# A change to a kernel

A Trainium2 kernel in Tile. Each change is traced through the code before it is run; then its result is given, and at the end why.

## The inputs

From the reference program:

~~~python
D_MODEL = 2048
BATCH = 1
SEQ = 256
DEPTH = 1
MEM_LEN = 256
D_FF = 5632
CONV_CH = 1536
CONV_WIDTH = 31
MLA_HEADS = 12
Q_LORA = 512
KV_LORA = 512
QK_NOPE = 128
QK_ROPE = 64
QK_DIM = QK_NOPE + QK_ROPE
V_HEAD = 128
MEM_HEADS = 4
MEM_HEAD_DIM = 256
N_BRANCH = 3
ROPE_THETA = 10000.0
EPS = 1e-6
Q_BLOCK = 128
IN_SIZES = (2 * CONV_CH, Q_LORA, KV_LORA, QK_ROPE, MEM_HEADS * MEM_HEAD_DIM, N_BRANCH * D_MODEL)
IN_COLS = 2 * CONV_CH + Q_LORA + KV_LORA + QK_ROPE + MEM_HEADS * MEM_HEAD_DIM + N_BRANCH * D_MODEL
kernel_name = "hybrid_gated_conformer_mla_memory_layer"
_first_inputs = setup_inputs
~~~

The reference program's inputs, by name, type and shape:

~~~text
x: float32 [1, 256, 2048]
mem: float32 [1, 256, 2048]
positions: int32 [1, 256]
g_ffn1: float32 [1, 2048]
w_ffn1_gu: float32 [1, 2048, 11264]
w_ffn1_down: float32 [1, 5632, 2048]
g_mix: float32 [1, 2048]
w_in: float32 [1, 2048, 11328]
b_gate: float32 [1, 6144]
conv_w: float32 [1, 31, 1536]
conv_b: float32 [1, 1536]
conv_ln_g: float32 [1, 1536]
conv_ln_b: float32 [1, 1536]
w_conv_out: float32 [1, 1536, 2048]
g_q_a: float32 [1, 512]
w_uq: float32 [1, 512, 2304]
g_kv_a: float32 [1, 512]
w_ukv: float32 [1, 512, 3072]
g_qnorm: float32 [1, 192]
g_knorm: float32 [1, 192]
w_mla_out: float32 [1, 1536, 2048]
g_mem: float32 [1, 2048]
w_mem_kv: float32 [1, 2048, 2048]
g_mqnorm: float32 [1, 256]
g_mknorm: float32 [1, 256]
w_mem_out: float32 [1, 1024, 2048]
w_out: float32 [1, 2048, 2048]
g_ffn2: float32 [1, 2048]
w_ffn2_gu: float32 [1, 2048, 11264]
w_ffn2_down: float32 [1, 5632, 2048]
~~~

## The kernel

This version passes the check below. Parts that the changes do not touch are left out, as marked.

~~~python
import heapq
import math
from contextlib import ExitStack
import numpy as np
import concourse.bass as bass
import concourse.tile as tile
from concourse import mybir
from concourse._compat import with_exitstack
from concourse.masks import make_identity
F32 = mybir.dt.float32
F32R = mybir.dt.float32r
I32 = mybir.dt.int32
AF = mybir.ActivationFunctionType
ALU = mybir.AluOpType
AX = mybir.AxisListType
P = 128
D = 2048
S = 256
D_FF = 5632
CONV_CH = 1536
CONV_W = 31
HEADS = 12
QK_NOPE = 128
QK_ROPE = 64
QK_DIM = 192
MEM_HEADS = 4
MEM_HD = 256
LORA = 512
EPS = 1e-6
ROPE_THETA = 10000.0
CB = 512
NCB = D // CB
PAD = CONV_W - 1
IN_CONV = 0
IN_CQ = 2 * CONV_CH
IN_CKV = IN_CQ + LORA
IN_KPE = IN_CKV + LORA
IN_MQ = IN_KPE + QK_ROPE
IN_GATE = IN_MQ + MEM_HEADS * MEM_HD
MASKED = -1.0e30
MAGIC = float(1.5 * 2.0 ** 23)
NB_GEN = 25
PAIRS = D // (2 * P)
HALF = D_FF // (4 * P)
SEVEN = (0, 2, 4)
N7 = len(SEVEN)
FFN_PLACES = [("raw", 8192)] * 3 + [("h", 8192)] * 3 + [("l", 8192)] * 3 + [("t", 6144), ("th", 6144), ("tl", 6144)]
def split_const(value, widths):
    parts, rest = [], value
    for w in widths:
        e = math.floor(math.log2(abs(rest)))
        q = 2.0 ** (e - w + 1)
        part = math.floor(rest / q) * q
        parts.append(float(part))
        rest -= part
    parts.append(float(np.float32(rest)))
    return parts
def inv_freqs():
    return (ROPE_THETA ** (-np.arange(0, QK_ROPE, 2) / QK_ROPE)).astype(np.float32)
class Layer:
    def __init__(self, ctx, tc, d, out):
        self.tc, self.nc, self.d, self.out = tc, tc.nc, d, out
        pool = lambda **kw: ctx.enter_context(tc.tile_pool(**kw))
# ... lines 64 to 68 left out
        self.mp = pool(name="mp", bufs=4, space=bass.MemoryType.PSUM)
        self.n = 0
        self.slots = self.rings = self.place_of_g = None
# ... lines 72 to 76 left out
    def ffn_stage(self):
        names = [t for t, _ in FFN_PLACES]
        order = {t: [i for i, n in enumerate(names) if n == t] for t in dict.fromkeys(names)}
        if self.rings is not None:
            for t, w in (("raw", "raw"), ("h", "wh"), ("l", "wl")):
                last = {i: -1 for i in order[t]}
                for age, j in enumerate(self.rings[w]):
                    if self.where[j] in last:
                        last[self.where[j]] = age
                order[t].sort(key=last.get)
        self.places([n for _, n in FFN_PLACES])
        self.rings, self.place_of_g = order, None
    def mix_stage(self):
        sizes, at, self.where = [], {}, {}
# ... lines 91 to 106 left out
    def places(self, sizes):
        if self.slots is not None:
            self.slots.close()
        self.slots = ExitStack()
        self.pools = [self.slots.enter_context(self.tc.tile_pool(name=self.nm("p"), bufs=1)) for _ in sizes]
    def at(self, i, shape, dt, name):
        return self.pools[i].tile([P] + list(shape), dt, tag="p", name=self.nm(name))
    def slot(self, tag, shape, dt, name=None):
        ring = self.rings[tag]
        i = ring.pop(0)
        ring.append(i)
        return self.at(i, shape, dt, name or tag)
    def gen2(self, at, shape, dt=F32, name="g"):
        return self.at(self.place_of_g[at], shape, dt, name)
    def nm(self, s):
        self.n += 1
        return f"{s}_{self.n}"
    def gen(self, shape, dt=F32, name="g"):
        return self.gp.tile([P] + list(shape), dt, tag="gen", name=self.nm(name))
    def const(self, shape, dt=F32, name="c"):
        n = self.nm(name)
        return self.cst.tile(shape, dt, tag=n, name=n)
    def small(self, shape, name="st"):
        return self.sp.tile([P] + list(shape), F32, tag="small", bufs=24, name=self.nm(name))
    def acc(self):
        return self.accp.tile([P, CB], F32, tag="acc", name=self.nm("acc"))
    def misc(self):
        return self.mp.tile([P, CB], F32, tag="misc", name=self.nm("misc"))
    def junk(self):
        return self.sp.tile([P, CB], F32, tag="junk", bufs=2, name=self.nm("junk"))
    def defer(self, chunks, fn):
        self.n += 1
        heapq.heappush(self.due, (self.clock + chunks, self.n, fn))
    def tick(self, chunks):
        self.clock += chunks
        while self.due and self.due[0][0] <= self.clock:
            heapq.heappop(self.due)[2]()
    def until(self, ready):
        while not ready():
            heapq.heappop(self.due)[2]()
    def flush(self):
        self.until(lambda: not self.due)
    def pinned(self, ins, pin=False):
        return self.tc.keep_in_program_order(ins) if pin or self.pin else ins
    def chunk(self, W, k0, kk, c0, N):
        nc = self.nc
        raw = self.slot("raw", [kk, N], F32)
        nc.sync.dma_start(out=raw, in_=W[k0 * P:(k0 + kk) * P, c0:c0 + N].rearrange("(k p) c -> p k c", p=P))
        wh = self.slot("wh", [kk, N], F32R)
        self.pinned(nc.scalar.copy(wh, raw))
        wl = self.slot("wl", [kk, N], F32R)
        self.pinned(nc.vector.tensor_tensor(out=wl, in0=raw, in1=wh.bitcast(F32), op=ALU.subtract))
        return wh, wl
    def linear(self, W, c0, N, xT, nk, ahead=()):
        nc = self.nc
        ps = [self.acc()[:, :N] for _ in range(2)]
        step = max(2, 1024 // N)
        ahead = list(ahead)
        for k0 in range(0, nk, step):
            kk = min(step, nk - k0)
            wh, wl = ahead.pop(0) if ahead else self.chunk(W, k0, kk, c0, N)
            for j in range(kk):
                kt = k0 + j
                xh, xl = xT(kt)
                st, sp = kt == 0, kt == nk - 1
                for tt in range(2):
                    t = slice(tt * P, tt * P + P)
                    nc.tensor.matmul(ps[tt], xh[:, t], wh[:, j, :], start=st, stop=False)
                    nc.tensor.matmul(ps[tt], xl[:, t], wh[:, j, :], start=False, stop=False)
                    nc.tensor.matmul(ps[tt], xh[:, t], wl[:, j, :], start=False, stop=sp)
            self.tick(kk * N / 1024.0)
        return ps
    def rsqrt_mean(self, ss, n, dim, out=None):
        gp = self.nc.gpsimd
        v = self.small([n], "v")
        gp.tensor_scalar(out=v, in0=ss, scalar1=1.0 / dim, scalar2=EPS, op0=ALU.mult, op1=ALU.add)
        r = self.small([n], "r") if out is None else out
        gp.tensor_tensor(out=r, in0=v, in1=self.mhalf[:, :n], op=ALU.pow)
        return r
    def sumsq(self, acc_ap, src, scale=1.0, pin=False):
        j = self.junk()
        shp = src.shape
        n = 1
        for s in shp[1:]:
            n *= s
        self.pinned(self.nc.scalar.activation(out=j[:, :n], in_=src, func=AF.Square, scale=scale,
                                              accum_out=acc_ap), pin)
    def split_from(self, h, l, src, scale=None):
        nc = self.nc
        if scale is None:
            self.pinned(nc.scalar.copy(h, src))
            self.pinned(nc.vector.tensor_tensor(out=l, in0=src, in1=h.bitcast(F32), op=ALU.subtract))
        else:
            self.pinned(nc.scalar.activation(out=h, in_=src, func=AF.Identity, scale=scale))
            self.pinned(nc.vector.scalar_tensor_tensor(out=l, in0=src, scalar=scale, in1=h.bitcast(F32),
                                                       op0=ALU.mult, op1=ALU.subtract))
    def block_T(self, src, gain, delay=0.0, step=0.0):
        nc = self.nc
        t = {"left": 2}
        def piece(j0):
            if j0 == 0:
                t["h"] = self.gen([4, S], F32R, "tH")
                t["l"] = self.gen([4, S], F32R, "tL")
            h, l = t["h"], t["l"]
            ps = self.misc().rearrange("p (j t) -> p j t", j=2)
            for j in range(2):
                for tt in range(2):
                    nc.tensor.transpose(ps[:, j, tt * P:(tt + 1) * P],
                                        src[:, tt, (j0 + j) * P:(j0 + j + 1) * P], self.ident)
            g0 = gain(j0)
            if g0 is None or isinstance(g0, float):
                self.split_from(h[:, j0:j0 + 2, :], l[:, j0:j0 + 2, :], ps, g0)
            else:
                for j in range(2):
                    self.split_from(h[:, j0 + j, :], l[:, j0 + j, :], ps[:, j, :], gain(j0 + j))
            t["left"] -= 1
        for i in range(2):
            if delay + i * step > 0:
                self.defer(delay + i * step, lambda i=i: piece(2 * i))
            else:
                piece(2 * i)
        return t
    def xT_fn(self, blocks):
        def get(kt):
            t = blocks[kt // 4]
            self.until(lambda: t["left"] < 2 - kt % 4 // 2)
            return t["h"][:, kt % 4, :], t["l"][:, kt % 4, :]
        return get
    def stats(self, xs, dim, delay, step=1.0, pin=False, t=None):
        t = {} if t is None else t
        ss = self.small([2, len(xs)], "ss")
        def one(c):
            for tt in range(2):
                self.sumsq(ss[:, tt, c:c + 1], xs[c][:, tt], pin=pin)
        def last():
            t["r"] = self.finish_stats(ss, dim)
        for c in range(len(xs)):
            self.defer(delay + step * c, lambda c=c: one(c))
        self.defer(delay + step * len(xs), last)
        return t
    def get(self, t, key="r"):
        self.until(lambda: key in t)
        return t[key]
    def setup(self):
        nc, d = self.nc, self.d
        self.ident = self.const([P, P], name="ident")
        make_identity(nc, self.ident)
        self.mhalf = self.const([P, 16], name="mhalf")
        nc.gpsimd.memset(self.mhalf, -0.5)
    def load_gains(self, rows, name, eng):
        st, total, spans = self.load_rows(rows, eng)
        return self.turn_rows(st, total, spans, name)
    def load_rows(self, rows, eng):
        total = sum(r.shape[0] // P for r in rows)
        st = self.gen([CB], F32, "rows")
        o, spans = 0, []
        for r in rows:
            n = r.shape[0] // P
            eng.dma_start(out=st[o:o + n, :P], in_=r.rearrange("(n p) -> n p", p=P))
            spans.append((o, n))
            o += n
        return st, total, spans
    def turn_rows(self, st, total, spans, name):
        nc = self.nc
        ps = self.misc()
        self.pinned(nc.tensor.transpose(ps[:, :total], st[:total, :P], self.ident[:total, :total]), name == "gains")
        cols = self.const([P, total], name=name)
        nc.scalar.copy(cols, ps[:, :total])
        return [cols[:, a:a + n] for a, n in spans]
    def load_mixer(self):
        nc, d = self.nc, self.d
        self.rows = self.load_rows(
            [d["g_mix"], d["g_ffn2"], d["conv_ln_g"], d["conv_ln_b"], d["conv_b"], d["g_q_a"],
             d["g_kv_a"], d["g_qnorm"][0:P], d["g_knorm"][0:P], d["g_mqnorm"], d["g_mknorm"]], nc.gpsimd)
        self.taps = []
        for b in range(3):
            st = self.gen([CB], F32, "taps")
            nc.gpsimd.dma_start(out=st[:CONV_W, :], in_=d["conv_w"][:, b * CB:(b + 1) * CB])
            self.taps.append(st)
    def setup_mixer(self):
        nc, d = self.nc, self.d
        (self.g_mix, self.g_ffn2, self.ln_g, self.ln_b, self.cv_b, self.g_q_a, self.g_kv_a,
         gqn, gkn, gmq, gmk) = self.turn_rows(*self.rows, "gains")
        self.g_nope = self.const([P, 1], name="g_nope")
        nc.vector.tensor_tensor(out=self.g_nope, in0=gqn, in1=gkn, op=ALU.mult)
# ... lines 292 to 302 left out
        self.mask = self.const([P, S], name="mask")
        nc.gpsimd.memset(self.mask, 0.0)
        nc.gpsimd.affine_select(out=self.mask, in_=self.mask, compare_op=ALU.is_ge, fill=MASKED, base=P,
                                pattern=[[-1, S]], channel_multiplier=1)
        self.ones = self.const([P, P], name="ones")
        nc.gpsimd.memset(self.ones, 1.0)
        self.eps = self.const([P, 1], name="eps")
        nc.gpsimd.memset(self.eps, EPS)
        self.rope_tables()
    def rope_tables(self):
# ... lines 313 to 316 left out
        for i, f in enumerate(inv_freqs()):
            nc.gpsimd.memset(invf[:, i:i + 1], float(f))
        pi_ = self.const([P, 2], I32, name="posi")
        nc.gpsimd.dma_start(out=pi_, in_=d["positions"].rearrange("(t p) -> p t", p=P),
                            )
        pf = self.const([P, 2], name="posf")
        self.pinned(v.tensor_copy(pf, pi_), True)
        W = self.gen([16, 2, H2], F32, "rope")
# ... lines 325 to 328 left out
        TWO_PI = 2.0 * math.pi
        BIG = 4096.0 * TWO_PI
        def nearest(out, src, per):
            v.tensor_scalar(out=fl(out), in0=fl(src), scalar1=1.0 / per, scalar2=MAGIC, op0=ALU.mult, op1=ALU.add)
            v.tensor_scalar(out=fl(out), in0=fl(out), scalar1=MAGIC, scalar2=None, op0=ALU.subtract)
        def sub(acc, n, c):
            v.scalar_tensor_tensor(out=fl(acc), in0=fl(n), scalar=-c, in1=fl(acc), op0=ALU.mult, op1=ALU.add)
# ... lines 336 to 352 left out
        LIM = 3.1415925
# ... lines 354 to 360 left out
        for nmq in ("g_qnorm", "g_knorm"):
            g = self.const([P, QK_ROPE], name="gr")
            nc.gpsimd.dma_start(out=g, in_=d[nmq][P:QK_DIM].partition_broadcast(P))
            C = self.const([P, 2, QK_ROPE], name="ropeC")
            Sn = self.const([P, 2, QK_ROPE], name="ropeS")
            for half in range(2):
                hs_ = slice(half * H2, (half + 1) * H2)
                ho_ = slice((1 - half) * H2, (2 - half) * H2)
                v.tensor_tensor(out=C[:, :, hs_], in0=cs, in1=g[:, hs_].unsqueeze(1).to_broadcast([P, 2, H2]),
                                op=ALU.mult)
# ... lines 371 to 374 left out
    def pair_chunk(self, W3, pr, cs, seven, step=4):
        nc = self.nc
        ka = slice(2 * pr * P, (2 * pr + 1) * P)
        kb = slice((2 * pr + 1) * P, (2 * pr + 2) * P)
        raw = self.slot("raw", [4, CB], F32)
        def split(src, tags, n, step):
            h = self.slot(tags[0], [n, CB], F32R)
            l = self.slot(tags[1], [n, CB], F32R)
            for o in range(0, n, step):
                r = slice(o, o + step)
                self.pinned(nc.scalar.copy(h[:, r], src[:, r]))
                self.pinned(nc.vector.tensor_tensor(out=l[:, r], in0=src[:, r], in1=h[:, r].bitcast(F32),
                                                    op=ALU.subtract))
            return [(h[:, i], l[:, i]) for i in range(n)]
        if not seven:
            for i, k in enumerate((ka, kb)):
                if step == 1:
                    for g in range(2):
                        self.pinned(nc.sync.dma_start(out=raw[:, 2 * i + g], in_=W3[k, g, cs]), self.pin_dma)
                else:
                    self.pinned(nc.sync.dma_start(out=raw[:, 2 * i:2 * i + 2], in_=W3[k, :, cs]), self.pin_dma)
            return split(raw, "hl", 4, step)
        nc.sync.dma_start(out=raw[:, 0:2], in_=W3[ka, :, cs])
        nc.sync.dma_start(out=raw[:, 2], in_=W3[kb, 1, cs])
        nc.sync.dma_start(out=raw[:, 3], in_=W3[kb, 0, cs])
        t = self.slot("t", [3, CB], F32)
        add = lambda o, x, y: nc.vector.tensor_tensor(out=o, in0=x, in1=y, op=ALU.add)
        add(t[:, 0:2], raw[:, 0:2], raw[:, 1:3])
        add(raw[:, 1], t[:, 0], raw[:, 2])
        add(t[:, 2], raw[:, 1], raw[:, 3])
        b11, t2, b22, b21 = split(raw, "hl", 4, 4)
        t1, t3, t4 = split(t, ("th", "tl"), 3, 3)
        return b11, t2, t1, t3, b21, t4, b22
    def mul(self, ps, x, w, st, sp):
        nc = self.nc
        (xh, xl), (wh, wl) = x, w
        nc.tensor.matmul(ps, xh, wh, start=st, stop=False)
        nc.tensor.matmul(ps, xl, wh, start=False, stop=False)
        nc.tensor.matmul(ps, xh, wl, start=False, stop=sp)
    def seven_forms(self, x, e):
        v = self.nc.vector
        v.tensor_tensor(out=e[:, 0:2], in0=x[:, 1:3], in1=x[:, 0:2], op=ALU.subtract)
        v.tensor_tensor(out=e[:, 2], in0=e[:, 1], in1=x[:, 0], op=ALU.add)
        v.tensor_tensor(out=x[:, 1], in0=x[:, 3], in1=e[:, 2], op=ALU.subtract)
        h = self.gen([7, P], F32R, "xsH")
        l = self.gen([7, P], F32R, "xsL")
        self.split_from(h[:, 0:4], l[:, 0:4], x)
        self.split_from(h[:, 4:7], l[:, 4:7], e)
        f = [(h[:, i], l[:, i]) for i in range(7)]
        return dict(a11=f[0], s3=f[1], a22=f[2], a12=f[3], s7=f[4], s5=f[5], s6=f[6])
    def eight_forms(self, x):
        hl = self.gen([2, 4, P], F32R, "xN")
        self.split_from(hl[:, 0], hl[:, 1], x)
        f = [(hl[:, 0, i], hl[:, 1, i]) for i in range(4)]
        return [[f[0], f[1]], [f[3], f[2]]]
    def pair_forms(self, xn, pr, g, seven):
        nc = self.nc
        ps = self.misc().rearrange("p (j t) -> p j t", j=4)
        o = 2 * (pr % 2)
        for j, (k, tt) in enumerate(((0, 0), (0, 1), (1, 1), (1, 0))):
            nc.tensor.transpose(ps[:, j], xn[:, tt, (o + k) * P:(o + k + 1) * P], self.ident)
        x = self.gen([7, P], F32, "xf")
        for k in range(2):
            nc.scalar.activation(out=x[:, 2 * k:2 * k + 2], in_=ps[:, 2 * k:2 * k + 2], func=AF.Identity,
                                 scale=g[:, 2 * pr + k:2 * pr + k + 1])
        return self.seven_forms(x[:, 0:4], x[:, 4:7]) if seven else self.eight_forms(x[:, 0:4])
    def quad(self, n8, n7, rest=None):
        return dict(F=[self.acc() for _ in range(4)], Q=None, E=None, begun=set(),
                    left=[n8 + n7] * 3 + [n8], done7=0, rest=rest)
    def put(self, q, i, x, w, last):
        self.mul(q["F"][i], x, w, i not in q["begun"], last)
        q["begun"].add(i)
    def eight(self, q, w, f, last=False):
        left = q["left"]
        for i in range(4):
            left[i] -= 1
        todo = [(2 * g + tt, k, g, tt) for k in range(2) for g in range(2) for tt in range(2)]
        for i, k, g, tt in sorted(todo) if last else todo:
            self.put(q, i, f[k][tt], w[2 * k + g], k == 1 and left[i] == 0)
    def seven(self, q, w, f):
        b11, t2, t1, t3, b21, t4, b22 = w
        if q["Q"] is None:
            q["Q"] = [self.misc() for _ in range(4)]
        st = q["done7"] == 0
        q["done7"] += 1
        for i, x, y in ((2, "s5", t1), (3, "s7", t3), (0, "a11", b11), (1, "s6", t2)):
            self.mul(q["Q"][i], f[x], y, st, q["done7"] == N7)
        for i, x, y in ((1, "a22", t4), (0, "a12", b21), (2, "s3", b22)):
            q["left"][i] -= 1
            self.put(q, i, f[x], y, q["left"][i] == 0)
        if q["done7"] == N7:
            self.remainders(q)
            q["done7"], q["Q"] = 0, None
            if q["rest"] is not None:
                q["rest"](q["E"])
    def remainders(self, q):
        nc, v = self.nc, self.nc.vector
        p1, q6, p5, p7 = q["Q"]
        q["E"] = e = [self.gen([2, CB], F32, "E") for _ in range(2)]
        nc.scalar.copy(e[0][:, 0], p1)
        v.tensor_tensor(out=e[0][:, 1], in0=q6, in1=e[0][:, 0], op=ALU.subtract)
        v.tensor_tensor(out=e[1][:, 0], in0=e[0][:, 1], in1=p5, op=ALU.subtract)
        v.scalar_tensor_tensor(out=e[0][:, 1], in0=e[0][:, 1], scalar=-1.0, in1=p7, op0=ALU.mult, op1=ALU.subtract)
        v.tensor_tensor(out=e[1][:, 1], in0=e[1][:, 0], in1=p7, op=ALU.add)
    def run_pairs(self, units, end=None):
        def chunk(n):
            _, pr, seven, _, W3, cs, _, _ = units[n]
            self.begun += 1
            return self.pair_chunk(W3, pr, cs, seven, 1 if self.begun == 1 else 2 if self.begun < 7 else 4)
        w = chunk(0)
        for n, (q, pr, seven, forms, W3, cs, last, after) in enumerate(units):
            q, f = q(), forms(pr)
            if n + 1 < len(units):
                nxt = chunk(n + 1)
            elif end is not None:
                end()
            if seven:
                self.seven(q, w, f)
            else:
                self.eight(q, w, f, last)
            w = nxt
            self.tick(4.0)
            after(q)
    def plain_run(self, W3, cs, blocks, after):
        get = self.xT_fn(blocks)
        def forms(pr):
            r = []
            for k in range(2):
                h, l = get(2 * pr + k)
                r.append([(h[:, tt * P:tt * P + P], l[:, tt * P:tt * P + P]) for tt in range(2)])
            return r
        q = self.lazy(lambda: self.quad(PAIRS, 0))
        return [(q, pr, False, forms, W3, cs, pr == PAIRS - 1, lambda q, pr=pr: after(pr, q)) for pr in range(PAIRS)]
    def mixed_run(self, W3, cs, forms, after):
        q = self.lazy(lambda: self.quad(PAIRS - N7, N7))
        return [(q, pr, pr in SEVEN, forms.__getitem__, W3, cs, pr == PAIRS - 1,
                 lambda q, pr=pr: after(pr, q)) for pr in range(PAIRS)]
    def prepare(self, forms, xs, c, gain, rstd_):
        rstd = self.get(rstd_)
        for tt in range(2):
            self.nc.scalar.activation(out=xs[c][:, tt], in_=xs[c][:, tt], func=AF.Identity, scale=rstd[:, tt:tt + 1])
        for pr in (2 * c, 2 * c + 1):
            forms[pr] = self.pair_forms(xs[c], pr, gain, pr in SEVEN)
    def lazy(self, make):
        got = []
        def get():
            if not got:
                got.append(make())
            return got[0]
        return get
    def ffn(self, W, forms, W_down, load, done, blocks=None, xs=None, gain=None, rstd_=None, between=None):
# ... lines 526 to 528 left out
        def turn(h):
            t = self.gen([2, 4, P], F32, "hT")
            hT.append(t)
            for pr in range(2):
                ps = self.misc().rearrange("p (j t) -> p j t", j=4)
                for j, (k, tt) in enumerate(((0, 0), (0, 1), (1, 1), (1, 0))):
                    nc.tensor.transpose(ps[:, j], h[:, tt, (2 * pr + k) * P:(2 * pr + k + 1) * P], self.ident)
                nc.scalar.copy(t[:, pr], ps)
        NB = D_FF // CB
        def after(b, pos, q):
            if b == 0 and blocks is not None and PAIRS - 5 <= pos < PAIRS - 1:
                self.prepare(forms, xs, pos - (PAIRS - 5), gain, rstd_)
            if b == NB - 1:
                forms.pop(pos)
                hidden(pos - (PAIRS - 2))
            if pos < PAIRS - 1:
                return
            F, E = q["F"], q["E"]
            if E is None:
                rstd = self.get(rstd_)
            if between is not None and b < 2:
                between[b]()
            sg = self.gen([2, CB], F32, "sg")
            h = self.gen([2, CB], F32, "h")
            for tt in range(2):
                if E is None:
                    nc.scalar.activation(out=sg[:, tt], in_=F[tt], func=AF.Silu, scale=rstd[:, tt:tt + 1])
                else:
                    nc.vector.tensor_tensor(out=sg[:, tt], in0=F[tt], in1=E[0][:, tt], op=ALU.add)
                    nc.scalar.activation(out=sg[:, tt], in_=sg[:, tt], func=AF.Silu)
            for tt in range(2):
                if E is None:
                    nc.vector.scalar_tensor_tensor(out=h[:, tt], in0=F[2 + tt], scalar=rstd[:, tt:tt + 1],
                                                   in1=sg[:, tt], op0=ALU.mult, op1=ALU.mult)
                else:
                    nc.vector.tensor_tensor(out=h[:, tt], in0=F[2 + tt], in1=E[1][:, tt], op=ALU.add)
            if E is not None:
                nc.vector.tensor_tensor(out=h, in0=h, in1=sg, op=ALU.mult)
            self.defer(4.0 * 6 - 1, lambda: turn(h))
        units = []
        for b in range(NB):
            cs = slice(b * CB, (b + 1) * CB)
            then = lambda pos, q, b=b: after(b, pos, q)
            if b == 0 and blocks is not None:
                units += self.plain_run(W3, cs, blocks, then)
            else:
                units += self.mixed_run(W3, cs, forms, then)
        hid = {}
        ys = {}
        def hidden(m):
            half, p = divmod(m, HALF)
            if half not in (0, 2) or m < 0:
                return
            pr = half // 2 * HALF + p
            self.until(lambda: pr // 2 < len(hT))
            x = hT[pr // 2][:, pr % 2]
            hid[pr] = (self.seven_forms(x, self.gen([3, P], F32, "xf")) if p in SEVEN else self.eight_forms(x))
        def rest(g):
            def add(E):
                for c in (0, 1):
                    nc.vector.scalar_tensor_tensor(out=ys[2 * g + c], in0=E[c], scalar=0.5, in1=ys[2 * g + c],
                                                   op0=ALU.mult, op1=ALU.add)
            return add
        runs = ((1, 0), (0, 0), (0, 1), (1, 1))
        q0 = self.lazy(lambda: self.quad(2 * (HALF - N7), 2 * N7, rest(0)))
        q1 = [self.lazy(lambda: self.quad(HALF - N7, N7, rest(1))) for _ in range(2)]
        for r, (g, half) in enumerate(runs):
            V = W_down[:, g * 2 * CB:(g + 1) * 2 * CB].rearrange("k (g f) -> k g f", g=2)
            q = q0 if g == 0 else q1[half]
            units += [(q, half * HALF + p, p in SEVEN, hid.__getitem__, V, slice(0, CB), p == HALF - 1 and r != 1,
                       lambda q, m=r * HALF + p: down(m, q)) for p in range(HALF)]
        def down(m, q):
            r, p = divmod(m, HALF)
            g, half = runs[r]
            if r in (1, 3):
                hid.pop(half * HALF + p)
            hidden(m + 2)
            if r < 2 and p == 0:
                for c in (2 * g, 2 * g + 1):
                    ys[c] = load(c)
            if p < HALF - 1 or r == 1:
                return
            for c in range(2):
                y = ys[2 * g + c]
                for tt in range(2):
                    nc.vector.scalar_tensor_tensor(out=y[:, tt], in0=q["F"][2 * c + tt], scalar=0.5, in1=y[:, tt],
                                                   op0=ALU.mult, op1=ALU.add)
                if r > 1:
                    done(2 * g + c, y)
        return units
    def finish_stats(self, ss, dim):
        s2 = self.small([2], "s2")
        self.nc.vector.tensor_reduce(out=s2, in_=ss, axis=AX.X, op=ALU.add)
        return self.rsqrt_mean(s2, 2, dim)
    def gains(self, name, c):
        g = getattr(self, name)
        return lambda j: g[:, 4 * c + j:4 * c + j + 1]
    def run(self):
# ... lines 627 to 631 left out
        mem_v = d["mem"].rearrange("(t p) c -> p t c", p=P)
        ms, memT, xs, forms = [], [], [], {}
        rmem, rstd = {}, {}
        self.kvd = [self.dp.tile([P, 2, CB], F32, tag=f"kv{c}", name=f"kv{c}") for c in range(NCB)]
        self.ssk = self.const([P, 2, 2, 2], name="ssmk")
        def load_in(to, v, c):
            x = self.gen([2, CB], F32, "x")
            n = CB // 2 if to is ms and c == 0 else CB
            for o in range(0, CB, n):
                self.pinned(nc.sync.dma_start(out=x[:, :, o:o + n], in_=v[:, :, c * CB + o:c * CB + o + n]), True)
            to.append(x)
        def turn_m(c):
            memT.append(self.block_T(ms[c], lambda j: self.g_mem[:, 4 * c + j:4 * c + j + 1], 0.0, 0.1))
        def mem_unit(g, pos, q):
            n = PAIRS * g + pos
            self.pin = False
            self.pin_dma = n < 4
# ... lines 649 to 652 left out
            if n == 2:
                self.stats(ms, D, 0.1, 2.0, True, rmem)
            if 3 <= n < 3 + NCB:
                load_in(xs, x_v, n - 3)
            if n == 6:
                self.stats(xs, D, 0.1, 2.0, True, rstd)
            if n in (9, 11, 13, 14):
                self.prepare(forms, xs, {9: 0, 11: 1, 13: 2, 14: 3}[n], self.g_ffn1, rstd)
            if pos < PAIRS - 1:
                return
            r = self.get(rmem)
            kv = []
            for c in range(2):
                t = self.gen([2, CB], F32, "mkv")
                kv.append(t)
                for tt in range(2):
                    nc.scalar.activation(out=t[:, tt], in_=q["F"][2 * c + tt], func=AF.Identity,
                                         scale=r[:, tt:tt + 1])
                nc.gpsimd.dma_start(out=self.kvd[2 * g + c], in_=t)
            if g == 0:
                for h in range(MEM_HEADS):
                    self.defer(4.0 + 4 * h, lambda h=h: self.head_sumsq(self.ssk, kv, h))
        self.g_ffn1, self.g_mem = self.load_gains([d["g_ffn1"], d["g_mem"]], "g1", nc.scalar)
        load_in(ms, mem_v, 0)
        turn_m(0)
        W3 = d["w_mem_kv"].rearrange("k (h g f) -> k h g f", h=2, g=2)
        units = []
        for g in range(2):
            units += self.plain_run(W3[:, g], slice(0, CB), memT, lambda pos, q, g=g: mem_unit(g, pos, q))
        xd = [self.dp.tile([P, 2, CB], F32, tag=f"xd{c}", name=f"xd{c}") for c in range(NCB)]
        xd2 = [self.dp.tile([P, 2, CB], F32, tag=f"xe{c}", name=f"xe{c}") for c in range(NCB)]
        xm, bm = [None] * NCB, [None] * NCB
        ahead = []
        def residual(v):
            def load(c):
                x = self.gen([2, CB], F32, "x")
                nc.gpsimd.dma_start(out=x, in_=v(c))
                return x
            return load
        def done1(c, x):
            nc.gpsimd.dma_start(out=xd[c], in_=x)
            xm[c] = x
            bm[c] = self.block_T(x, self.gains("g_mix", c), *((24.0, 2.0) if c < 2 else (1.0, 1.0)))
        def end1():
            self.mix_stage()
            ahead.extend(self.chunk(d["w_in"], k0, 2, CONV_CH, CB) for k0 in (0, 2))
        units += self.ffn(d["w_ffn1_gu"], forms, d["w_ffn1_down"], residual(lambda c: x_v[:, :, c * CB:(c + 1) * CB]),
                          done1, between=(self.load_mixer, self.setup_mixer))
        self.run_pairs(units, end1)
        rstd = self.stats(xm, D, 2.5, 1.0)
        merged = self.mixer(self.xT_fn(bm), rstd, ahead)
        mT = merged
        xs, blocks = [], []
        for c in range(NCB):
            x = self.gen([2, CB], F32, "x1")
            nc.gpsimd.dma_start(out=x, in_=xd[c])
            xs.append(x)
        for c in range(NCB):
            ps = self.linear(d["w_out"], c * CB, CB, self.xT_fn(mT), D // P)
            for tt in range(2):
                nc.vector.tensor_tensor(out=xs[c][:, tt], in0=ps[tt], in1=xs[c][:, tt], op=ALU.add)
            blocks.append(self.block_T(xs[c], self.gains("g_ffn2", c), 1.0, 1.0))
        rstd = self.stats(xs, D, 2.5, 1.0)
        self.ffn_stage()
        for c in range(NCB):
            nc.gpsimd.dma_start(out=xd2[c], in_=xs[c])
        def done2(c, x):
            for tt in range(2):
                nc.scalar.dma_start(out=out_v[:, tt, c * CB:(c + 1) * CB], in_=x[:, tt])
        self.run_pairs(self.ffn(d["w_ffn2_gu"], {}, d["w_ffn2_down"], residual(lambda c: xd2[c]), done2,
                                blocks, xs, self.g_ffn2, rstd))
        self.slots.close()
    def mixer(self, xT, rstd_, ahead):
        nc, d = self.nc, self.d
        W = d["w_in"]
        KT = D // P
        aT = [self.gen2(i, [3, PAD + S], F32, "aT") for i in range(4)]
        ys = [self.gen2(4 + i, [4, S], F32, "y") for i in range(3)]
        for a in aT:
            nc.gpsimd.memset(a[:, :, 0:PAD], 0.0)
        for b in range(3):
            p2 = self.linear(W, CONV_CH + b * CB, CB, xT, KT, ahead if b == 0 else ())
            if b == 0:
                r0 = self.get(rstd_)
                self.rmix = rstd = self.const([P, 2], name="rmix")
                nc.vector.tensor_copy(rstd, r0)
            sg = self.gen([2, CB], F32, "csg")
            for tt in range(2):
                nc.scalar.activation(out=sg[:, tt], in_=p2[tt], func=AF.Sigmoid, scale=rstd[:, tt:tt + 1])
            p1 = self.linear(W, b * CB, CB, xT, KT)
            a = self.gen([2, CB], F32, "ca")
            for tt in range(2):
                nc.vector.scalar_tensor_tensor(out=a[:, tt], in0=p1[tt], scalar=rstd[:, tt:tt + 1], in1=sg[:, tt],
                                               op0=ALU.mult, op1=ALU.mult)
            def piece(j0, a, b):
                ps = self.misc().rearrange("p (j t) -> p j t", j=2)
                for j in range(2):
                    for tt in range(2):
                        nc.tensor.transpose(ps[:, j, tt * P:(tt + 1) * P],
                                            a[:, tt, (j0 + j) * P:(j0 + j + 1) * P], self.ident)
                for j in range(2):
                    ch = 4 * b + j0 + j
                    dst = aT[ch // 3][:, ch % 3, :]
                    nc.scalar.copy(dst[:, PAD:], ps[:, j])
                    nc.scalar.activation(out=ys[ch // 4][:, ch % 4], in_=dst[:, 0:S], func=AF.Identity,
                                         scale=self.cw[:, ch, 0:1], bias=self.cv_b[:, ch:ch + 1])
            for i in range(2):
                self.defer(2.0 + 1.5 * i, lambda i=i, a=a, b=b: piece(2 * i, a, b))
        cqT = self.latent(W, IN_CQ, xT, KT, self.g_q_a)
        ckvT = self.latent(W, IN_CKV, xT, KT, self.g_kv_a)
        mq = [self.gen([2, CB], F32, "mq") for _ in range(2)]
        ssq = self.const([P, 2, 2, 2], name="ssmq")
        kpe = self.const([P, 2, QK_ROPE], name="kpe")
        sskp = self.const([P, 2, 1], name="sskp")
        def q_head(h, src):
            i, hh = h // 2, h % 2
            sl = slice(hh * MEM_HD, (hh + 1) * MEM_HD)
            for tt in range(2):
                nc.scalar.activation(out=mq[i][:, tt, sl], in_=src[tt], func=AF.Identity, scale=rstd[:, tt:tt + 1])
            self.defer(1.0 + 1.5 * h, lambda: self.head_sumsq(ssq, mq, h))
        ps = self.linear(W, IN_KPE, QK_ROPE + MEM_HD, xT, KT)
        for tt in range(2):
            nc.vector.tensor_scalar(out=kpe[:, tt], in0=ps[tt][:, 0:QK_ROPE], scalar1=rstd[:, tt:tt + 1],
                                    scalar2=None, op0=ALU.mult)
            self.sumsq(sskp[:, tt], kpe[:, tt])
        q_head(0, [p[:, QK_ROPE:] for p in ps])
        ps = self.linear(W, IN_MQ + MEM_HD, 2 * MEM_HD, xT, KT)
        q_head(1, [p[:, 0:MEM_HD] for p in ps])
        q_head(2, [p[:, MEM_HD:] for p in ps])
        ps = self.linear(W, IN_MQ + 3 * MEM_HD, MEM_HD, xT, KT)
        q_head(3, ps)
        C, Sn = self.rope["g_knorm"]
# ... lines 785 to 787 left out
        nc.vector.tensor_tensor(out=t[:, :, 0:H2], in0=kpe[:, :, H2:], in1=Sn[:, :, 0:H2], op=ALU.mult)
        nc.vector.tensor_tensor(out=t[:, :, H2:], in0=kpe[:, :, 0:H2], in1=Sn[:, :, H2:], op=ALU.mult)
        nc.vector.tensor_tensor(out=krot, in0=kpe, in1=C, op=ALU.mult)
        nc.vector.tensor_tensor(out=krot, in0=krot, in1=t, op=ALU.add)
        kv = []
        for c in range(NCB):
            t = self.gen([2, CB], F32, "mkv")
            nc.gpsimd.dma_start(out=t, in_=self.kvd[c])
            kv.append(t)
        self.flush()
        omT = self.mem_attention(mq, kv[:2], kv[2:], ssq, self.ssk)
        oT = [{"h": self.gen([4, S], F32R, "oH"), "l": self.gen([4, S], F32R, "oL"), "left": 0} for _ in range(3)]
        merged = [None] * NCB
        gates = {}
        def gate(i, c):
            gates[i, c] = self.gate_block(W, xT, i, c)
        def y_c(c):
            ps = self.linear(d["w_mem_out"], c * CB, CB, self.xT_fn(omT), 8)
            m = merged[c] = self.gen([2, CB], F32, "merged")
            g = gates.pop((2, c))
            for tt in range(2):
                nc.vector.scalar_tensor_tensor(out=m[:, tt], in0=g[:, tt], scalar=1.0, in1=ps[tt],
                                               op0=ALU.add, op1=ALU.mult)
        for c in range(NCB):
            gate(2, c)
        self.flush()
        fill = [[lambda: y_c(0), lambda: y_c(1)], [lambda: y_c(2), lambda: y_c(3)]]
        fill += [[lambda c=c: gate(1, c)] for c in range(NCB)]
        for pr in range(HEADS // 2):
            self.mla_pair(pr, cqT, ckvT, krot, sskp, oT)
            for f in fill[pr]:
                f()
        yT = self.conv(aT, ys)
        def add(c, ps, g):
            for tt in range(2):
                t = self.sp.tile([P, CB], F32, tag="junk", bufs=2, name=self.nm("madd"))
                nc.vector.scalar_tensor_tensor(out=t, in0=g[:, tt], scalar=1.0, in1=ps[tt],
                                               op0=ALU.add, op1=ALU.mult)
                nc.vector.tensor_tensor(out=merged[c][:, tt], in0=t, in1=merged[c][:, tt], op=ALU.add)
        for c in range(NCB):
            gate(0, c)
        self.flush()
        for c in range(NCB):
            ps = self.linear(d["w_conv_out"], c * CB, CB, self.xT_fn(yT), 12)
            add(c, ps, gates.pop((0, c)))
        mT = []
        for c in range(NCB):
            ps = self.linear(d["w_mla_out"], c * CB, CB, self.xT_fn(oT), 12)
            add(c, ps, gates.pop((1, c)))
            mT.append(self.block_T(merged[c], lambda j: 0.5, 1.0, 1.0))
        return mT
    def gate_block(self, W, xT, i, c):
        nc = self.nc
        off = i * D + c * CB
        ps = self.linear(W, IN_GATE + off, CB, xT, D // P)
        bias = self.slot("bg", [CB], F32)
        nc.gpsimd.dma_start(out=bias, in_=self.d["b_gate"][off:off + CB].partition_broadcast(P))
        g = self.gen([2, CB], F32, "gate")
        for tt in range(2):
            nc.vector.scalar_tensor_tensor(out=g[:, tt], in0=ps[tt], scalar=self.rmix[:, tt:tt + 1], in1=bias,
                                           op0=ALU.mult, op1=ALU.add)
            nc.scalar.activation(out=g[:, tt], in_=g[:, tt], func=AF.Tanh, scale=0.5)
        return g
    def latent(self, W, c0, xT, KT, gain):
        nc = self.nc
        ps = self.linear(W, c0, CB, xT, KT)
        c = self.gen([2, CB], F32, "lat")
        for tt in range(2):
            nc.scalar.activation(out=c[:, tt], in_=ps[tt], func=AF.Identity, scale=self.rmix[:, tt:tt + 1])
        t = self.block_T(c, lambda j: gain[:, j:j + 1], 1.0, 1.0)
        rr = self.const([P, 2], name="rlat")
        def norm():
            ss = self.small([2], "ssl")
            for tt in range(2):
                self.sumsq(ss[:, tt:tt + 1], c[:, tt])
            self.rsqrt_mean(ss, 2, LORA, rr)
        self.defer(3.0, norm)
        return t, rr
    def conv(self, aT, ys):
        nc = self.nc
        for k in range(1, CONV_W):
            for ch in range(12):
                y = ys[ch // 4][:, ch % 4]
                nc.vector.scalar_tensor_tensor(out=y, in0=aT[ch // 3][:, ch % 3, k:k + S],
                                               scalar=self.cw[:, ch, k:k + 1], in1=y, op0=ALU.mult, op1=ALU.add)
        def channel_mean(tiles):
            t = self.gen([4, S], F32, "lns")
            nc.vector.tensor_tensor(out=t, in0=tiles[0], in1=tiles[1], op=ALU.add)
            nc.vector.tensor_tensor(out=t, in0=t, in1=tiles[2], op=ALU.add)
            nc.vector.tensor_tensor(out=t[:, 0:2], in0=t[:, 0:2], in1=t[:, 2:4], op=ALU.add)
            nc.vector.tensor_tensor(out=t[:, 0], in0=t[:, 0], in1=t[:, 1], op=ALU.add)
            ps = self.misc()
            nc.tensor.matmul(ps[:, :S], self.ones, t[:, 0], start=True, stop=True)
            return ps[:, :S]
        m = self.gen2(0, [4, S], F32, "lnm")
        yT = []
        def centre():
            nc.scalar.activation(out=m[:, 0], in_=channel_mean(ys), func=AF.Identity, scale=1.0 / CONV_CH)
            for y in ys:
                nc.vector.tensor_tensor(out=y, in0=y, in1=m[:, 0:1].to_broadcast([P, 4, S]), op=ALU.subtract)
            self.sq = [self.gen2(1 + i, [4, S], F32, "lnq") for i in range(3)]
            for y, q in zip(ys, self.sq):
                nc.scalar.activation(out=q, in_=y, func=AF.Square)
        def scale():
            nc.scalar.activation(out=m[:, 1], in_=channel_mean(self.sq), func=AF.Sqrt, scale=1.0 / CONV_CH,
                                 bias=self.eps)
            nc.vector.reciprocal(m[:, 2], m[:, 1])
        def third(b):
            y = ys[b]
            nc.vector.tensor_tensor(out=y, in0=y, in1=m[:, 2:3].to_broadcast([P, 4, S]), op=ALU.mult)
            for j in range(4):
                ch = 4 * b + j
                nc.scalar.activation(out=y[:, j], in_=y[:, j], func=AF.Silu, scale=self.ln_g[:, ch:ch + 1],
                                     bias=self.ln_b[:, ch:ch + 1])
            h = self.gen2(1 + 2 * b, [4, S], F32R, "yH")
            l = self.gen2(2 + 2 * b, [4, S], F32R, "yL") if b < 2 else self.gen([4, S], F32R, "yL")
            self.split_from(h, l, y)
            yT.append({"h": h, "l": l, "left": 0})
        self.defer(8.0, centre)
        self.defer(14.0, scale)
# ... lines 908 to 910 left out
    def head_sumsq(self, ss, tiles, h):
        i, hh = h // 2, h % 2
        for tt in range(2):
            self.sumsq(ss[:, i, tt, hh:hh + 1], tiles[i][:, tt, hh * MEM_HD:(hh + 1) * MEM_HD])
    def mem_attention(self, mq, mk, mv, ssq, ssk):
# ... lines 916 to 919 left out
        scale = MEM_HD ** -0.5
        fl = lambda a: a.rearrange("p a b c -> p (a b c)")
        self.rsqrt_mean(fl(ssk), 8, MEM_HD, fl(rk))
        rq = self.rsqrt_mean(fl(ssq), 8, MEM_HD)
        nc.gpsimd.tensor_scalar(out=fl(sq), in0=rq, scalar1=scale, scalar2=None, op0=ALU.mult)
        nc.gpsimd.tensor_scalar(out=fl(nsq), in0=rq, scalar1=-scale, scalar2=None, op0=ALU.mult)
        omT = [{"h": self.gen([4, S], F32R, "omH"), "l": self.gen([4, S], F32R, "omL"), "left": 0}
               for _ in range(2)]
        def keys(h):
            i, hh = h // 2, h % 2
            hd = slice(hh * MEM_HD, (hh + 1) * MEM_HD)
            for tt in range(2):
                nc.vector.tensor_scalar(out=mk[i][:, tt, hd], in0=mk[i][:, tt, hd], scalar1=rk[:, i, tt, hh:hh + 1],
                                        scalar2=None, op0=ALU.mult)
        def turn(h, t):
            i, hh = h // 2, h % 2
            qk = t["qk"] = self.gen([2, 2, S], F32, "mqk")
            for w, src in ((0, mq[i]), (1, mk[i])):
# ... lines 938 to 942 left out
                if w == 0:
                    for dc in range(2):
                        nc.scalar.activation(out=qk[:, 0, dc], in_=ps[:, dc], func=AF.Identity,
                                             scale=self.g_mm[:, dc:dc + 1])
                else:
                    nc.vector.tensor_copy(qk[:, 1], ps)
        def scores(h, t):
# ... lines 950 to 970 left out
        def probs(h, t):
            e = t["e"]
            ps = self.misc().rearrange("p (j t) -> p j t", j=2)
            for kt in range(2):
                for tt in range(2):
                    nc.tensor.transpose(ps[:, kt, tt * P:(tt + 1) * P], e[:, 0, tt, kt * P:(kt + 1) * P], self.ident)
            nc.scalar.copy(e[:, 1], ps)
        def values(h, t):
            i, hh = h // 2, h % 2
            e = t["e"]
            o = self.misc().rearrange("p (j t) -> p j t", j=2)
            for dv in range(2):
                c = hh * MEM_HD + dv * P
                for kt in range(2):
                    nc.tensor.matmul(o[:, dv], mv[i][:, kt, c:c + P], e[:, 1, kt], start=kt == 0, stop=kt == 1)
            self.split_from(omT[i]["h"][:, 2 * hh:2 * hh + 2], omT[i]["l"][:, 2 * hh:2 * hh + 2], o)
# ... lines 987 to 992 left out
    def mla_pair(self, pr, cqT, ckvT, krot, sskp, oT):
# ... lines 994 to 997 left out
        H2 = QK_ROPE // 2
        pq = self.linear(d["w_uq"], pr * 2 * QK_DIM, 2 * QK_DIM, self.xT_fn([cq]), 4)
        qk = self.gen([2, 2, 2, P], F32, "qk")
        rv = self.gen([2, 2, 2, P], F32, "rv")
        ssq = self.small([2, 2], "ssq")
        C, Sn = self.rope["g_qnorm"]
        for tt in range(2):
# ... lines 1005 to 1009 left out
            tmp = self.sp.tile([P, 2, QK_ROPE], F32, tag="rt", bufs=2, name=self.nm("rt"))
# ... lines 1011 to 1017 left out
        nsq = self.small([2, 2], "nsq")
        gp = nc.gpsimd
        for tt in range(2):
            gp.tensor_scalar(out=sq[:, tt], in0=rq[:, tt], scalar1=rcq[:, tt:tt + 1], scalar2=QK_DIM ** -0.5,
                             op0=ALU.mult, op1=ALU.mult)
        fl = lambda a: a.rearrange("p a b -> p (a b)")
        gp.tensor_scalar(out=fl(nsq), in0=fl(sq), scalar1=-1.0, scalar2=None, op0=ALU.mult)
        pk = self.linear(d["w_ukv"], pr * CB, CB, self.xT_fn([ck]), 4)
        k4 = [pk[tt].rearrange("p (h w d) -> p h w d", h=2, w=2) for tt in range(2)]
        ssk = self.small([2, 2], "ssk")
        for tt in range(2):
            for h in range(2):
                self.sumsq(ssk[:, tt, h:h + 1], k4[tt][:, h, 0], scale=rck[:, tt:tt + 1])
        for tt in range(2):
# ... lines 1032 to 1034 left out
        for tt in range(2):
            gp.tensor_scalar(out=rkn[:, tt], in0=rk[:, tt], scalar1=rck[:, tt:tt + 1], scalar2=None, op0=ALU.mult)
        for tt in range(2):
# ... lines 1038 to 1043 left out
        T = {}
        def turn():
            qkT = T["qk"] = self.gen([2, 2, S], F32, "qkT")
            roT = T["ro"] = self.slot("bg", [2, S], F32, "roT")
            for w in range(2):
# ... lines 1049 to 1052 left out
                if w == 0:
                    nc.scalar.activation(out=qkT[:, 0], in_=ps, func=AF.Identity, scale=self.g_nope)
                else:
                    v.tensor_copy(qkT[:, 1], ps)
            ps = self.misc().rearrange("p (w t) -> p w t", w=2)
# ... lines 1058 to 1062 left out
        def scores(h):
            qkT, roT = T["qk"], T["ro"]
            hr = slice(h * QK_ROPE, (h + 1) * QK_ROPE)
            sc = self.misc()
            for tt, (o, n, _) in enumerate(parts):
                t = slice(tt * P, tt * P + P)
                nc.tensor.matmul(sc[:, o:o + n], qkT[:, 0, h, t], qkT[:, 1, h, 0:n], start=True, stop=False)
                nc.tensor.matmul(sc[:, o:o + n], roT[hr, 0, t], roT[hr, 1, 0:n], start=False, stop=True)
# ... lines 1071 to 1086 left out
        def probs(h):
            e = T["e", h]
            ps = self.misc()
            for j in range(3):
                nc.tensor.transpose(ps[:, j * P:(j + 1) * P], e[:, j * P:(j + 1) * P], self.ident)
            nc.scalar.copy(e[:, 2 * S:2 * S + 3 * P], ps[:, 0:3 * P])
        def values(h):
            e, head = T["e", h], 2 * pr + h
            o = self.misc()[:, :S]
            nc.tensor.matmul(o, rv[:, 0, 1, h], e[:, 2 * S:3 * S], start=True, stop=False)
            nc.tensor.matmul(o[:, P:], rv[:, 1, 1, h], e[:, 3 * S:3 * S + P], start=False, stop=True)
            t = oT[head // 4]
            self.split_from(t["h"][:, head % 4], t["l"][:, head % 4], o)
# ... lines 1100 to 1105 left out
def tile_hybrid_layer(ctx: ExitStack, tc: tile.TileContext, *aps):
    d = {n: a for n, a in zip(_INS, aps)}
    Layer(ctx, tc, {n: a[0] for n, a in d.items()}, aps[len(_INS)][0]).run()
_INS = ["x", "mem", "positions", "g_ffn1", "w_ffn1_gu", "w_ffn1_down", "g_mix", "w_in", "b_gate", "conv_w",
# ... lines 1110 to 1112 left out
_OUTS = [((1, S, D), "float32")]
def kernel(**inputs):
# ... lines 1115 to 1118 left out
    for name in _INS:
        a = np.ascontiguousarray(inputs[name])
        arrays[f"in_{name}_dram"] = a
        args.append(nc.dram_tensor(f"in_{name}_dram", a.shape, mybir.dt.from_np(a.dtype), kind="ExternalInput").ap())
    for i, (shape, dtype) in enumerate(_OUTS):
        dt = mybir.dt.from_np(np.dtype(dtype))
        args.append(nc.dram_tensor(f"out_{i}_dram", shape, dt, kind="ExternalOutput").ap())
# ... lines 1126 to 1130 left out
~~~

## The check

Each version is built for the chip and then run in the instruction-level simulator with its race detector on. The run must end, and the outputs must be finite and agree with the reference within bounds. A version can fail by a data race, a semaphore race, a deadlock, NaN or inf, wrong values, a read of memory that it has not written, or a refusal by the build. The simulator fills memory that was never written with NaN and refuses most reads of bytes that still belong to an earlier tile. Tile gives a tile its slot at its first write; tiles of one tag take their slots in the order in which the code first writes them, while other ready work may be reordered; a deadlock over slots is found when the kernel is built.

## Change 1, to the kernel above

~~~diff
--- before.py
+++ after.py
@@ -436,7 +436,7 @@
         x = self.gen([7, P], F32, "xf")
         for k in range(2):
             nc.scalar.activation(out=x[:, 2 * k:2 * k + 2], in_=ps[:, 2 * k:2 * k + 2], func=AF.Identity,
-                                 scale=g[:, 2 * pr + k:2 * pr + k + 1])
+                                 scale=0.5 if g is None else g[:, 2 * pr + k:2 * pr + k + 1])
         return self.seven_forms(x[:, 0:4], x[:, 4:7]) if seven else self.eight_forms(x[:, 0:4])
     def quad(self, n8, n7, rest=None):
         return dict(F=[self.acc() for _ in range(4)], Q=None, E=None, begun=set(),
@@ -701,26 +701,49 @@
         self.run_pairs(units, end1)
         rstd = self.stats(xm, D, 2.5, 1.0)
         merged = self.mixer(self.xT_fn(bm), rstd, ahead)
-        mT = merged
         xs, blocks = [], []
         for c in range(NCB):
             x = self.gen([2, CB], F32, "x1")
             nc.gpsimd.dma_start(out=x, in_=xd[c])
             xs.append(x)
-        for c in range(NCB):
-            ps = self.linear(d["w_out"], c * CB, CB, self.xT_fn(mT), D // P)
-            for tt in range(2):
-                nc.vector.tensor_tensor(out=xs[c][:, tt], in0=ps[tt], in1=xs[c][:, tt], op=ALU.add)
-            blocks.append(self.block_T(xs[c], self.gains("g_ffn2", c), 1.0, 1.0))
-        rstd = self.stats(xs, D, 2.5, 1.0)
+        rstd = {}
+        forms = {}
+        def form(pr):
+            if pr not in forms:
+                forms[pr] = self.pair_forms(merged[pr // 2], pr, None, pr in SEVEN)
+            return forms[pr]
+        def joined(g, pos, q):
+            if g == 0 and pos + 2 < PAIRS:
+                form(pos + 2)
+            if g == 1:
+                forms.pop(pos)
+            if q["E"] is not None and pos == SEVEN[-1]:
+                for c in range(2):
+                    x = xs[2 * g + c]
+                    nc.vector.tensor_tensor(out=x, in0=q["E"][c], in1=x, op=ALU.add)
+            if pos < PAIRS - 1:
+                return
+            for c in (2 * g, 2 * g + 1):
+                x = xs[c]
+                for tt in range(2):
+                    nc.vector.tensor_tensor(out=x[:, tt], in0=q["F"][2 * (c % 2) + tt], in1=x[:, tt], op=ALU.add)
+                nc.gpsimd.dma_start(out=xd2[c], in_=x)
+                blocks.append(self.block_T(x, self.gains("g_ffn2", c), *((24.0, 2.0) if g == 0 else (1.0, 1.0))))
+            if g == 1:
+                self.stats(xs, D, 2.5, 1.0, t=rstd)
         self.ffn_stage()
-        for c in range(NCB):
-            nc.gpsimd.dma_start(out=xd2[c], in_=xs[c])
+        units = []
+        for g in range(2):
+            V = d["w_out"][:, g * 2 * CB:(g + 1) * 2 * CB].rearrange("k (g f) -> k g f", g=2)
+            q = self.lazy(lambda: self.quad(PAIRS - N7, N7))
+            units += [(q, pr, pr in SEVEN, form, V, slice(0, CB), pr == PAIRS - 1,
+                       lambda q, pr=pr, g=g: joined(g, pr, q)) for pr in range(PAIRS)]
         def done2(c, x):
             for tt in range(2):
                 nc.scalar.dma_start(out=out_v[:, tt, c * CB:(c + 1) * CB], in_=x[:, tt])
-        self.run_pairs(self.ffn(d["w_ffn2_gu"], {}, d["w_ffn2_down"], residual(lambda c: xd2[c]), done2,
-                                blocks, xs, self.g_ffn2, rstd))
+        units += self.ffn(d["w_ffn2_gu"], {}, d["w_ffn2_down"], residual(lambda c: xd2[c]), done2,
+                          blocks, xs, self.g_ffn2, rstd)
+        self.run_pairs(units)
         self.slots.close()
     def mixer(self, xT, rstd_, ahead):
         nc, d = self.nc, self.d
@@ -830,12 +853,10 @@
         for c in range(NCB):
             ps = self.linear(d["w_conv_out"], c * CB, CB, self.xT_fn(yT), 12)
             add(c, ps, gates.pop((0, c)))
-        mT = []
         for c in range(NCB):
             ps = self.linear(d["w_mla_out"], c * CB, CB, self.xT_fn(oT), 12)
             add(c, ps, gates.pop((1, c)))
-            mT.append(self.block_T(merged[c], lambda j: 0.5, 1.0, 1.0))
-        return mT
+        return merged
     def gate_block(self, W, xT, i, c):
         nc = self.nc
         off = i * D + c * CB
~~~

### Trace

1. The diff, in order.
 - `pair_forms`: the activation scale becomes the immediate 0.5 when `g is None`. It touches one misc PSUM bank and one gen `xf` tile.
 - `run`: `mT = merged` and the four `linear` calls on `w_out` go, with the `block_T` and `stats` calls after them. New are `rstd = {}`, `forms`, `form(pr)` and `joined(g, pos, q)`. These touch gen tiles, acc and misc banks, and DRAM `xd2`.
 - `ffn_stage()` now comes before the `w_out` work, so `w_out` uses the rings raw/h/l/t/th/tl.
 - Two groups of 8 units over `w_out` are built, each with a lazy quad. The ffn units are appended, and a single `run_pairs(units)` runs them all.
 - `mixer`: `block_T(merged[c], 0.5)` goes, and `merged` is returned as raw [P, 2, 512] tiles.

2. Is scale 0.5 legal, and applied once? The Trainium skill states that ACTIVATE takes its scale as an immediate or as a per-partition pointer. The removed `block_T` call had the same factor through `lambda j: 0.5`. `x` is then split unscaled by `split_from(h, l, x)`, and `joined` adds F and E without a factor. One factor of 0.5 remains, so the arithmetic agrees.

3. Are the indices of the new units right? For g=0, V = `w_out[:, 0:1024]` viewed as [k, 2, 512], and `cs` is 0:512. F[2c+tt] therefore holds column block c of that half, matching `q["F"][2 * (c % 2) + tt]`. `merged[pr // 2]` with `o = 2 * (pr % 2)` selects k-tiles 2pr and 2pr+1. For pr=5 this is merged[2], offset 2, giving global tiles 10 and 11, which are the rows in `ka` and `kb`. The indices hold.

4. Do the accumulation flags close? The quad is `quad(5, 3)`, with left [8, 8, 8, 5]. Pairs 0, 2 and 4 take `seven`, which decrements entries 0 to 2. Pairs 1, 3, 5, 6 and 7 take `eight`, which decrements all four. At pair 7 every entry reaches 0, so stop is set on k=1. F[3] is begun first at pair 1 with start. Each F is its own acc tile, so no start flag clears another group.

5. Names and late reads. `blocks` is empty when `plain_run` is built, but `get` indexes it only when its units run, after both groups have appended four entries. `rstd` is a dict filled by `stats(..., t=rstd)`, and that parameter exists. `lazy(lambda: self.quad(...))` captures no loop variable; `g` and `pr` are bound as defaults. Nothing is read before its binding.

6. Does the gen pool of 25 hold? At `form(7)`, made after pos 5 of g=0, an upper count is merged[3] 1, xs 4, forms 3*2 + 5 = 11, `xf` 1 and possibly E 2, total 19. In the ffn's first run it is xs 4, blocks 8, forms 11 and `xf` 1, total 24. Both are below 25, and the largest [2, CB] or [4, S] tile is 4096 bytes, as before.

7. Does the misc pool hold? It is printed as `self.mp = pool(name="mp", bufs=4, space=bass.MemoryType.PSUM)`, and every `misc()` tile carries the tag "misc". Run the first trips:
 - Unit (g=0, pr=0): `q, f = q(), forms(pr)` calls `form(0)`. `pair_forms` takes one misc tile, which becomes free after its two activations read it.
 - `chunk(1)` uses no PSUM. Then `self.seven(q, w, f)` finds `q["Q"] is None` and sets `q["Q"] = [self.misc() for _ in range(4)]`. Four matmul groups write those tiles, so all 4 slots are held. `done7` becomes 1.
 - The only reads of the Q tiles are in `remainders(q)`, called when `q["done7"] == N7`, that is 3. It is reached by pairs 0, 2 and 4, so at pos 4.
 - `tick(4.0)`, then `after(q)` is `joined(0, 0, q)`. Its line `if g == 0 and pos + 2 < PAIRS: form(pos + 2)` calls `form(2)`. That calls `pair_forms`, whose `ps = self.misc()...` is written by `nc.tensor.transpose(ps[:, j], ...)`.
 This fifth misc tile needs a slot while all four belong to Q.

8. Can a Q tile be released before that transpose? Each Q tile still has accessors in the code: matmuls of pair 2, matmuls of pair 4, then `remainders`. The pair 2 matmuls, for instance `self.mul(q["Q"][0], f["s5"], t1, ...)`, read `f` from `form(2)`. Those operands come from the h and l tiles split out of `x`, and `x` comes from the transposes waiting for the slot. The chain is: transpose of form 2 → free misc slot → last reader of a Q tile → pair 2 matmul → operand from form 2 → that transpose. This is a cycle over data, so reordering ready work cannot break it.

9. Could the misc slots be filled in another order? First writes of one tag follow code order: form 0's tile, the four Q tiles, then form 2's tile. After form 0's tile frees its slot, the Q tiles occupy exactly four. Even without `form(2)` at pos 0, `forms(1)` for unit 1 meets the same wall, because pair 1 is not built before Q opens either.

10. Why does the starting kernel not meet this with the same 4 banks? In `ffn`, `prepare` runs at `PAIRS - 5 <= pos < PAIRS - 1` of the plain run b=0, where no Q exists. In the down projection, `hidden` builds forms from SBUF `hT` without a misc tile. `turn(h)` is deferred by 23 chunks from the end of a run, so with 4 per unit it fires at the sixth tick, in unit pos 5, after `remainders` at pos 4. In `mem_unit` the prepares also fall in plain runs. The new `block_T` delay of 24 for g=0 likewise fires at the sixth tick of g=1. Only the `form` calls made at positions 0 to 3 fall inside the Q window.

11. Remaining places. acc: g=1's quad is first written after `joined(0, 7)` has read all four F tiles, so its banks come free. The bufs of `accp` stand in left-out lines. `xd2[c]` is written after both tt adds to `x`, and `residual` reads it much later through tracked tiles. E is read at `pos == SEVEN[-1]`, after `remainders` set it in the same unit. No earlier fault appears in these.

12. Weighing. Operands, indices, flags and the gen count all close. The misc pool does not: four Q banks are live from pair 0 to pair 4 of the first `w_out` group, while the operands of pairs 2 and 4 need a misc bank to be transposed. The cycle is present on every schedule, and slot cycles are found when the kernel is built, ahead of any run result. The forecast is a deadlock over PSUM slots.

Verdict before the run: it deadlocks (chance of passing: 3 in 100).

### Result

The version deadlocked.

~~~text
DeadlockException: Deadlock detected!
Tile raw_2540_13344 (needed by I-13345, InstDMACopy from kernel.py::395) is waiting for a slot of tag 'p' of pool 'p_2463' (bufs=1); all of that tag's slots are held by raw_2517_13203.
Tile raw_2543_13375 (needed by I-13376, InstDMACopy from kernel.py::397) is waiting for a slot of tag 'p' of pool 'p_2462' (bufs=1); all of that tag's slots are held by raw_2526_13254.
Tile h_2527_13257 (needed by I-13259, InstTensorCopy from kernel.py::385) is waiting for a slot of tag 'p' of pool 'p_2465' (bufs=1); all of that tag's slots are held by h_2503_13115.
Tile misc_2494_13079 (needed by I-13080, InstMatmult from kernel.py::435) is waiting for a slot of tag 'misc' of pool 'mp' (bufs=4); all of that tag's slots are held by misc_2490_13054, misc_2491_13055, misc_2492_13056, misc_2493_13057.
Tile h_2519_13211 (needed by I-13213, InstTensorCopy from kernel.py::385) is waiting for a slot of tag 'p' of pool 'p_2464' (bufs=1); all of that tag's slots are held by h_2488_13050.
Tile th_2521_13215 (needed by I-13217, InstTensorCopy from kernel.py::385) is waiting for a slot of tag 'p' of pool 'p_2471' (bufs=1); all of that tag's slots are held by th_2505_13119.
Tile raw_2557_13425 (needed by I-13426, InstDMACopy from kernel.py::395) is waiting for a slot of tag 'p' of pool 'p_2461' (bufs=1); all of that tag's slots are held by raw_2534_13302.
Tile h_2535_13305 (needed by I-13307, InstTensorCopy from kernel.py::385) is waiting for a slot of tag 'p' of pool 'p_2466' (bufs=1); all of that tag's slots are held by h_2511_13161.
If the tiles on a line above must be live at the same time, raise bufs= for their tag or give some of them another tag.
  line 1147, in kernel: with tile.TileContext(nc) as tc:
~~~

## Trying a fix

Steps 7 and 8 found this: misc_2494, wanted by I-13080 at line 435, is the fifth tile, and misc_2490 to misc_2493 are the four Q banks. The raw, h and th lines are followers. A repair must transpose every form up to pair 5 before Q opens.

~~~diff
--- before.py
+++ after.py
@@ -733,4 +733,6 @@
                 self.stats(xs, D, 2.5, 1.0, t=rstd)
         self.ffn_stage()
+        for pr in range(SEVEN[-1] + 2):
+            form(pr)
         units = []
         for g in range(2):
~~~

Forms 0 to 5 now exist before pair 0, so the calls at positions 0 to 3 find them cached; forms 6 and 7 follow `remainders`. The early forms hold 3*2 + 3 = 9 gen tiles. With four merged, four xs and one xf tile that is at most 18 of 25. Group 1 reuses all forms. The new order could expose a fault in the hand-over to the ffn or in the left-out accumulator pool, but the printed counts close. Chance of passing: 85 in 100.

The patched version passed the check.

The run confirms that building forms 0 to 5 before the first `w_out` unit removes the deadlock; the patched version was not run on a chip. The patch cures the fault and moves forms 0 to 5 out of those units. "must transpose every form up to pair 5" is one form too strict: form 5 is needed early only because `joined` calls it at position 3, and unit 5 itself comes after `remainders`. Forms 1 and 3 are used by units inside the Q window, so in this unit order they belong among the early ones. "at most 18" omits `oT` and gate tiles that the mixer may still hold.

## Why change 1 failed

The deciding rule is arithmetic from the code: a tile that feeds the last reader of every tile in a full set of slots of its own tag has to get its slot before that set is taken. The message confirms it.

In the starting kernel, the second `ffn` call runs `prepare` during its plain run b=0, before it opens any Q; for the first, `mem_unit` runs `prepare` in a plain run. `hidden` itself takes no misc tile.

On a chip. The build stops while the instructions are being ordered, so no program exists and nothing reaches a chip.

The trace in hindsight. The forecast was right, by the real cause. Steps 7 and 8 decided it.

Step 8 is false in a detail: "`self.mul(q["Q"][0], f["s5"], t1, ...)`". The code has `(2, "s5", t1)`, so s5 goes to Q[2], and Q[0] takes a11 with b11. The cycle is unchanged.

Step 10 is half false: the block_T of g=0 "likewise fires at the sixth tick of g=1". With `(24.0, 2.0)` the first piece is due at 24, the sixth tick, and the second at 26, the seventh. Both follow `remainders`, and the patched version keeps these delays.

Step 10 on `mem_unit` holds from printed lines: `if n in (9, 11, 13, 14):` calls `prepare`, and its units come from `plain_run`. Step 11 on `accp` depends on left-out lines. Step 9's variant without `form(2)` is not run.

To carry over. When operand preparation that needs a PSUM tile is moved into a loop that keeps accumulators of the same tag open over several units, count the slots held from the first open to the last read, and check that every later operand of those accumulators is prepared before the opening or has a slot left.
